# Redistribution of the high/low key and query splits between engines, tile pools and program positions around the start of the attention loop

A Trainium2 kernel in Tile, reviewed for correctness before it was run.

## The reference

~~~python
import jax, jax.numpy as jnp
from jax import lax
import numpy as np
D_MODEL = 1024
BATCH = 1
SEQ = 1024
DEPTH = 1
GRID_W = 64
CTX_LEN = 256
MIX_WIDTH = D_MODEL
POOL_WIDTH = MIX_WIDTH // 2
N_POOL_GROUPS = 4
POOL_GROUP_DIM = POOL_WIDTH // N_POOL_GROUPS
POOL_WINDOWS = (2, 4, 8, 16)
ATTN_WIDTH = MIX_WIDTH - POOL_WIDTH
N_HEADS = 8
HEAD_DIM = ATTN_WIDTH // N_HEADS
NA_KH = 8
NA_KW = 16
NA_QB = 16
NA_KB = 32
NA_NCB = GRID_W // NA_QB
D_FF = 4 * D_MODEL
N_MOD = 6
EPS = 1e-6
kernel_name = 'hybrid_pool_natten_dit_block'
def _rmsnorm(x, g):
    x32 = x.astype(jnp.float32)
    y = x32 * lax.rsqrt(jnp.mean(x32 * x32, axis=-1, keepdims=True) + EPS)
    return (y * g.astype(jnp.float32)).astype(x.dtype)
def _modulate(x, gain, shift, scale):
    return _rmsnorm(x, gain) * (1 + scale) + shift
def _project(h, w_in_l):
    p = h @ w_in_l
    B, L, _ = p.shape
    u = p[..., :POOL_WIDTH]
    q, k, v = jnp.split(p[..., POOL_WIDTH:], 3, axis=-1)
    shp = (B, L, N_HEADS, HEAD_DIM)
    return u, q.reshape(shp), k.reshape(shp), v.reshape(shp)
def _pool_mixer(u, pool_w, pool_scale):
    B, L, _ = u.shape
    u32 = u.reshape(B, L, N_POOL_GROUPS, POOL_GROUP_DIM).astype(jnp.float32)
    cs = jnp.concatenate([jnp.zeros_like(u32[:, :1]), jnp.cumsum(u32, axis=1)], axis=1)
    t = jnp.arange(L)
    diffs = []
    for g, w in enumerate(POOL_WINDOWS):
        lo = w // 2
        hi = w - 1 - lo
        start = jnp.clip(t - lo, 0, L)
        end = jnp.clip(t + hi + 1, 0, L)
        count = (end - start).astype(jnp.float32)[None, :, None]
        diffs.append((cs[:, end, g] - cs[:, start, g]) / count - u32[:, :, g])
    d = jnp.stack(diffs, axis=2).astype(u.dtype)
    y = jnp.einsum('blgc,gcd->blgd', d, pool_w)
    return y.reshape(B, L, POOL_WIDTH) * pool_scale
def _na_column_tables():
    qcol = np.arange(GRID_W).reshape(NA_NCB, NA_QB)
    q_start = np.clip(qcol - NA_KW // 2, 0, GRID_W - NA_KW)
    kc0 = np.clip(np.arange(NA_NCB) * NA_QB - NA_KW // 2, 0, GRID_W - NA_KB)
    col_idx = kc0[:, None] + np.arange(NA_KB)
    kc = col_idx[:, None, :]
    mask = (kc >= q_start[:, :, None]) & (kc < q_start[:, :, None] + NA_KW)
    dc = np.clip(kc - qcol[:, :, None] + NA_KW - 1, 0, 2 * NA_KW - 2)
    return col_idx.astype(np.int32), mask, dc.astype(np.int32)
def _neighbourhood_attention(q, k, v, k_ctx, v_ctx, rpb):
    B, L, H, Dh = q.shape
    rows = L // GRID_W
    kh = min(NA_KH, rows)
    col_np, mask_np, dc_np = _na_column_tables()
    col_idx = jnp.asarray(col_np)
    col_mask = jnp.asarray(mask_np)[:, :, None, :]
    dc_idx = jnp.asarray(dc_np)[:, :, None, :]
    qg = q.reshape(B, rows, GRID_W, H, Dh)
    kg = k.reshape(B, rows, GRID_W, H, Dh)
    vg = v.reshape(B, rows, GRID_W, H, Dh)
    scale = Dh ** -0.5
    n_loc = kh * NA_KB
    def row_block(r):
        rs = jnp.clip(r - kh // 2, 0, rows - kh)
        q_r = lax.dynamic_index_in_dim(qg, r, axis=1, keepdims=False).reshape(B, NA_NCB, NA_QB, H, Dh)
        k_b = lax.dynamic_slice_in_dim(kg, rs, kh, axis=1)[:, :, col_idx]
        v_b = lax.dynamic_slice_in_dim(vg, rs, kh, axis=1)[:, :, col_idx]
        s_loc = jnp.einsum('bnqhd,brnkhd->bhnqrk', q_r, k_b).astype(jnp.float32) * scale
        dr_idx = rs + jnp.arange(kh) - r + (NA_KH - 1)
        bias = rpb[:, dr_idx[None, None, :, None], dc_idx]
        s_loc = jnp.where(col_mask, s_loc + bias.astype(jnp.float32), -jnp.inf)
        s_ctx = jnp.einsum('bnqhd,bkhd->bhnqk', q_r, k_ctx).astype(jnp.float32) * scale
        s = jnp.concatenate([s_loc.reshape(B, H, NA_NCB, NA_QB, n_loc), s_ctx], axis=-1)
        p = jax.nn.softmax(s, axis=-1).astype(v.dtype)
        p_loc = p[..., :n_loc].reshape(B, H, NA_NCB, NA_QB, kh, NA_KB)
        p_ctx = p[..., n_loc:]
        o = (jnp.einsum('bhnqrk,brnkhd->bnqhd', p_loc, v_b)
             + jnp.einsum('bhnqk,bkhd->bnqhd', p_ctx, v_ctx))
        return o.reshape(B, GRID_W, H, Dh)
    out = lax.map(row_block, jnp.arange(rows))
    return jnp.moveaxis(out, 0, 1).reshape(B, L, H * Dh)
def _context_attention(q, k, v):
    B, C, H, Dh = q.shape
    s = jnp.einsum('bqhd,bkhd->bhqk', q, k).astype(jnp.float32) * (Dh ** -0.5)
    p = jax.nn.softmax(s, axis=-1).astype(v.dtype)
    return jnp.einsum('bhqk,bkhd->bqhd', p, v).reshape(B, C, H * Dh)
def _sq_relu_mlp(h, w1, w2):
    return jnp.square(jax.nn.relu(h @ w1)) @ w2
def setup_inputs(seed: int = 0) -> dict:
    key = jax.random.key(seed)
    ks = jax.random.split(key, 17)
    D = D_MODEL
    nrm = jax.random.normal
    return {
        'x': nrm(ks[0], (BATCH, SEQ, D), jnp.float32),
        'c': nrm(ks[1], (BATCH, D), jnp.float32),
        'ctx': nrm(ks[2], (BATCH, CTX_LEN, D), jnp.float32),
        'c_ctx': nrm(ks[3], (D,), jnp.float32),
        'w_mod': nrm(ks[4], (DEPTH, D, N_MOD * D), jnp.float32) * (0.5 * D ** -0.5),
        'b_mod': nrm(ks[5], (DEPTH, N_MOD * D), jnp.float32) * 0.02,
        'g_pre_mix': 1.0 + 0.1 * nrm(ks[6], (DEPTH, D), jnp.float32),
        'g_post_mix': 1.0 + 0.1 * nrm(ks[7], (DEPTH, D), jnp.float32),
        'g_pre_mlp': 1.0 + 0.1 * nrm(ks[8], (DEPTH, D), jnp.float32),
        'g_post_mlp': 1.0 + 0.1 * nrm(ks[9], (DEPTH, D), jnp.float32),
        'w_in': nrm(ks[10], (DEPTH, D, POOL_WIDTH + 3 * ATTN_WIDTH), jnp.float32) * D ** -0.5,
        'pool_w': nrm(ks[11], (DEPTH, N_POOL_GROUPS, POOL_GROUP_DIM, POOL_GROUP_DIM), jnp.float32) * POOL_GROUP_DIM ** -0.5,
        'pool_scale': 1.0 + 0.1 * nrm(ks[12], (DEPTH, POOL_WIDTH), jnp.float32),
        'rpb': 0.1 * nrm(ks[13], (DEPTH, N_HEADS, 2 * NA_KH - 1, 2 * NA_KW - 1), jnp.float32),
        'w_out': nrm(ks[14], (DEPTH, MIX_WIDTH, D), jnp.float32) * MIX_WIDTH ** -0.5,
        'w_mlp_in': nrm(ks[15], (DEPTH, D, D_FF), jnp.float32) * D ** -0.5,
        'w_mlp_out': nrm(ks[16], (DEPTH, D_FF, D), jnp.float32) * D_FF ** -0.5,
    }
def reference(x, c, ctx, c_ctx, w_mod, b_mod, g_pre_mix, g_post_mix, g_pre_mlp, g_post_mlp,
              w_in, pool_w, pool_scale, rpb, w_out, w_mlp_in, w_mlp_out):
    for l in range(DEPTH):
        last = l == DEPTH - 1
        mod_x = (jax.nn.silu(c) @ w_mod[l] + b_mod[l])[:, None, :]
        mod_c = jax.nn.silu(c_ctx) @ w_mod[l] + b_mod[l]
        sh1, sc1, gt1, sh2, sc2, gt2 = jnp.split(mod_x, N_MOD, axis=-1)
        csh1, csc1, cgt1, csh2, csc2, cgt2 = jnp.split(mod_c, N_MOD, axis=-1)
        h_x = _modulate(x, g_pre_mix[l], sh1, sc1)
        h_c = _modulate(ctx, g_pre_mix[l], csh1, csc1)
        u_x, q_x, k_x, v_x = _project(h_x, w_in[l])
        u_c, q_c, k_c, v_c = _project(h_c, w_in[l])
        attn_x = _neighbourhood_attention(q_x, k_x, v_x, k_c, v_c, rpb[l])
        mix_x = jnp.concatenate([_pool_mixer(u_x, pool_w[l], pool_scale[l]), attn_x], axis=-1) @ w_out[l]
        x = x + gt1 * _rmsnorm(mix_x, g_post_mix[l])
        y_x = _sq_relu_mlp(_modulate(x, g_pre_mlp[l], sh2, sc2), w_mlp_in[l], w_mlp_out[l])
        x = x + gt2 * _rmsnorm(y_x, g_post_mlp[l])
        if not last:
            attn_c = _context_attention(q_c, k_c, v_c)
            mix_c = jnp.concatenate([_pool_mixer(u_c, pool_w[l], pool_scale[l]), attn_c], axis=-1) @ w_out[l]
            ctx = ctx + cgt1 * _rmsnorm(mix_c, g_post_mix[l])
            y_c = _sq_relu_mlp(_modulate(ctx, g_pre_mlp[l], csh2, csc2), w_mlp_in[l], w_mlp_out[l])
            ctx = ctx + cgt2 * _rmsnorm(y_c, g_post_mlp[l])
    return x
_drawn_inputs = setup_inputs
def setup_inputs(seed=0):
    import zlib
    import numpy as np
    out = dict(_drawn_inputs(seed))
    spreads = {}
    factors = {'rpb': 8.0}
    for name, (base, spread) in spreads.items():
        noise = np.random.default_rng([zlib.crc32(name.encode()), seed]).standard_normal(out[name].shape)
        drawn = base * np.exp(spread * noise) if base else spread * noise
        out[name] = __import__('jax').numpy.asarray(drawn.astype(out[name].dtype))
    for name, factor in factors.items():
        out[name] = (out[name] * factor).astype(out[name].dtype)
    return out
~~~

## The kernel before

This version passed the check below.

Parts that the change does not touch are left out, as marked.

~~~python
from contextlib import ExitStack, contextmanager
from itertools import chain, islice
import numpy as np
import concourse.bass as bass
import concourse.tile as tile
from concourse import mybir
from concourse.masks import make_identity
from concourse._compat import with_exitstack
F32 = mybir.dt.float32
F32R = mybir.dt.float32r
AF = mybir.ActivationFunctionType
ALU = mybir.AluOpType
PSUM = bass.MemoryType.PSUM
DRAM = bass.MemoryType.DRAM
P = 128
D = 1024
KT = D // P
SEQ = 1024
NT = SEQ // P
CTX = 256
GW = 64
NH = 8
HD = 64
KH, KW = 8, 16
ROWS = SEQ // GW
DFF = 4096
EPS = 1e-6
WINDOWS = (2, 4, 8, 16)
BIG = 3.0e38
QR, QC = 16, 8
NM = GW // QC
NLOC = 3 * P
NKEY = NLOC + CTX
TR, TC = 31, 31
ULEN = QR * TC - 7
# ... lines 36 to 64 left out
def hybrid_block(ctx, tc, x, ctx_in, w_mod, b_mod, gp1, gp2, w_in, pool_w, rpb, w_out, w1, w2, vectors,
# ... lines 66 to 68 left out
    const = ctx.enter_context(tc.tile_pool(name="const", bufs=1))
    wraw = ctx.enter_context(tc.tile_pool(name="wraw", bufs=4))
    whl = ctx.enter_context(tc.tile_pool(name="whl", bufs=8))
    act = ctx.enter_context(tc.tile_pool(name="act", bufs=33))
    small = ctx.enter_context(tc.tile_pool(name="small", bufs=1))
    dram = ctx.enter_context(tc.tile_pool(name="dram", bufs=1, space=DRAM))
    def cst(name, shape, dt=F32):
        return const.tile(shape, dt, tag=name, name=name)
    def sm(name, n, bufs=1):
        return small.tile([P, n], F32, tag=name.split("_")[0], name=name, bufs=bufs)
    def page(name, dt=F32):
        return act.tile([P, 1024], dt, tag="pg", name=name)
    @contextmanager
    def in_order(*engines):
# ... lines 83 to 87 left out
        for i in block.bb.instructions[n:]:
            if i.engine in engines:
                if i.engine in last:
                    tc.add_manual_dep(i, last[i.engine].name,
# ... lines 92 to 138 left out
    def load(name, src):
        raw = wraw.tile([P, 1024], F32, tag="raw", name=f"{name}w")
        nc.sync.dma_start(raw.rearrange("p (a b) -> p a b", b=src.shape[-1]), src)
        return raw
    def high_low(name, raw, factor=1.0):
        hi = whl.tile([P, 1024], F32R, tag="hl", name=f"{name}h")
        lo = whl.tile([P, 1024], F32R, tag="hl", name=f"{name}l")
# ... lines 146 to 151 left out
    def wk(w, k, lo, c, n):
        return w[k // 2][lo][:, (k % 2) * 512 + c : (k % 2) * 512 + c + n]
    def three(ps, ahi, alo, bhi, blo, first, last, more=False):
        nc.tensor.matmul(ps, ahi, bhi, start=first, stop=False, skip_group_check=more)
        nc.tensor.matmul(ps, ahi, blo, start=False, stop=False, skip_group_check=more)
        nc.tensor.matmul(ps, alo, bhi, start=False, stop=last, skip_group_check=more)
    def modulated(tmp, name, src, scale, shift, hi, lo, n, on_act=False, kept=None):
        h = tmp.tile([P, 512], F32, tag="t", name=f"{name}t", bufs=7)[:, :n] if kept is None else kept
# ... lines 160 to 194 left out
    def mod_out(name, acc):
        gates[name] = dram.tile([1, D], F32, tag=f"g{name}", name=f"g{name}")
# ... lines 197 to 203 left out
    ps_t = ctx.enter_context(tc.tile_pool(name="ps_t", bufs=2, space=PSUM))
    def lasting(name):
        return ps_t.tile([P, 512], F32, tag="T", name=name)
    sx = cst("sx", [P, KT])
    a2, s2 = cst("a2", [P, KT]), cst("s2", [P, KT])
    with tc.tile_pool(name="ps1", bufs=6, space=PSUM) as ps1, tc.tile_pool(name="tmp1", bufs=3) as tmp:
        def bank(name):
            if name[:2] == "pm" or name in ("pxt1_0", "pxt0_2", "pxt1_7", "pct2", "pct3"):
                return lasting(name)
            return ps1.tile([P, 512], F32, tag="mm", name=name)
        def once(name, shape):
            return tmp.tile(shape, F32, tag=name, name=name, bufs=1)
        ET = mybir.EngineType
# ... lines 217 to 260 left out
        def turned(pts, ns, ks):
            for k in ks:
                for n in ns:
                    nc.tensor.transpose(pts[k][:, (n % 4) * P : (n % 4 + 1) * P], xn[n][:, k * P : (k + 1) * P], ident)
        def by_bands(copy, h, ks):
            for k in ks:
                if xT[k] is None:
# ... lines 268 to 312 left out
        def mod_kept(q, pm):
            mr = tmp.tile([P, 256], F32, tag="mrow", name=f"mrow{q}", bufs=2)
# ... lines 315 to 321 left out
        def shift_scale(q, mr):
# ... lines 323 to 327 left out
            for v in range(2):
# ... lines 329 to 332 left out
                else:
                    nc.vector.scalar_tensor_tensor(s1[v][:, hs], pv[:, 0, v], -1.0, b_sh[:, hs], mul, sub)
        hx = [[None] * KT for _ in range(2)]
        def latent(b, k):
# ... lines 337 to 351 left out
        def kept_sums(b, j):
            if up[j] is None:
                up[j] = page(f"u{j}")
            nc.scalar.copy(up[j].rearrange("p (r m c) -> p m r c", r=QR, m=NM)[:, 4 * b : 4 * b + 4],
                           pus[b][j].rearrange("p (m r c) -> p m r c", m=4, r=QR))
        def latents(q):
# ... lines 358 to 360 left out
        wu0h, wu0l = (whl.tile([P, 1024], F32R, tag="hl", name=f"wu0{n}") for n in "hl")
# ... lines 362 to 367 left out
        mr = mod_kept(0, pm)
        nc.scalar.copy(wu0h, raw_u[0])
        wgt.append((wu0h, wu0l))
        turned_in(1, (4, 5, 6, 7), (3,))
        shift_scale(0, mr)
        turned_in(1, (4, 5, 6, 7), (2, 7))
        nc.vector.tensor_tensor(wu0l, raw_u[0], wu0h.bitcast(F32), sub)
        latent(0, 0)
        latent(0, 1)
# ... lines 377 to 407 left out
        def stored_sum(name, place, a, b):
            stored[name] = dram.tile([P, 4, 512], F32, tag=f"tok{name}", name=f"tok{name}")
# ... lines 410 to 417 left out
        combined = {(n, of): dram.tile([P, 5, 256], F32, tag=f"w{of}{n}", name=f"w{of}{n}")[:, :4]
# ... lines 419 to 486 left out
        kept_row = dram.tile([P, D], F32, tag="row", name="row")
        def mod_parts(name, c, n):
            accs[name] = mod_begin(name, c, page)
            yield
            for k in range(n):
                mod_add(accs[name], mod_part(name, c, k), sx, k)
                if name == "sh" and k == KT - 1:
                    nc.gpsimd.dma_start(kept_row, accs[name])
                yield
        def column_sums(name, acc, bank):
            nc.scalar.copy(acc[:, :256], mod_sums_of(name, acc, bank))
        def columns_of(name, to):
            nc.gpsimd.dma_start(to, gates[name].rearrange("o (k p) -> p (o k)", p=P))
        scale2 = cst("sc2", [P, KT])
        rest.append(mod_parts("sh", 3, KT))
        rest.append(mod_parts("sc", 4, KT // 2))
        def token_group(ps, w, hk):
            for k in range(KT):
# ... lines 505 to 508 left out
        pwh, pwl = (tmp.tile([P, 512], F32R, tag=f"pw{n}", name=f"pw{n}", bufs=1) for n in "hl")
        dT = []
        def pooled(g, up):
# ... lines 512 to 521 left out
            ed = tmp.tile([P, 16], F32, tag="ed", name=f"ed{g}", bufs=2)
# ... lines 523 to 531 left out
            nc.vector.scalar_tensor_tensor(dp[:, lo : SEQ - hi], cur[:, : SEQ - w + 1], 1.0 / w,
                                           up[:, lo : SEQ - hi], mul, sub)
            nc.vector.tensor_tensor(ed[:, :lo], ed[:, :lo], edg[:, g, :lo], mul)
            nc.vector.tensor_tensor(dp[:, :lo], ed[:, :lo], up[:, :lo], sub)
            if hi:
                nc.vector.tensor_tensor(ed[:, 8 : 8 + hi], ed[:, 8 : 8 + hi], edg[:, g, 8 : 8 + hi], mul)
                nc.vector.tensor_tensor(dp[:, SEQ - hi :], ed[:, 8 : 8 + hi], up[:, SEQ - hi :], sub)
            return dp
        differences = [None] * 4
# ... lines 541 to 545 left out
        def context_keys(j, ks):
            if j not in pkc:
                pkc[j] = bank(f"pkc{j}")
            for k in ks:
# ... lines 550 to 553 left out
        def context_kept(j):
            nc.scalar.copy(kc[:, j], pkc[j][:, :CTX])
            nc.vector.tensor_tensor(kc[:, j], kc[:, j], pkc[j][:, CTX:], add)
        for js, ks in (((0, 1), range(6)), ((0, 1), (6, 7)), ((2, 3), range(KT))):
# ... lines 558 to 581 left out
        def pool_mixed(g):
            mp = mix["A11"][g] = wraw.tile([P, 1024], F32R, tag="raw", name=f"mix0_{g}")
# ... lines 584 to 595 left out
        with tc.issue_after(last[ET.DVE]), tc.issue_after(last[ET.Activation]):
            for i in range(2):
                ps = bank(f"pvc{i}")
                token_group(ps, wgt, ctx_tok(i))
                nc.scalar.copy(vcp[:, i * 512 : (i + 1) * 512], ps)
                if i == 0:
                    difference(1)
# ... lines 603 to 609 left out
        def token_raw(name):
            raw = [tmp.tile([P, 512], F32, tag="t", name=f"{name}r{i}", bufs=7) for i in range(4)]
# ... lines 612 to 627 left out
        def pair_split(i):
            n, of = pairs[i]
            scale = 1.0 if of == "K" else -HD ** -0.5
            weights[n, of] = high_low(f"w{of}{n}", raws.pop(i), scale if n == "B11" else -scale)
        rows = [("sc", 4, k) for k in range(4, KT)] + [("a", 2, k) for k in range(KT)]
        def row_load(i):
            raws[rows[i]] = mod_part(*rows[i])
        def row_sum(i):
            name, _, k = rows[i]
            if name not in accs:
                accs[name] = mod_begin(name, 2, page)
            mod_add(accs[name], raws.pop(rows[i]), sx, k)
# ... lines 640 to 645 left out
        def fetch(n=1):
            for get, _, i in islice(loads, n):
                get(i)
        def use(step):
            for _, put, i in islice(uses, len(plan[step + 1]) if step + 1 < len(plan) else 0):
                put(i)
                fetch()
        def seventh(ps, j, a, w, begin):
            hi, lo = w
            for k in range(4):
                o = k * 256 + j * P
                three(ps, hi[:, o : o + P], lo[:, o : o + P], *rows_of[a][k], begin and k == 0, k == 3, more=not begin)
        vp = [page(f"v{i}") for i in range(4)]
        sraw = {}
        for n, m in enumerate((4, 5, 6, 7, 0, 1, 2, 3)):
            ps = bank(f"pv{m}")
            token_group(ps, wgt, lat_tok(m // 4, m % 4))
            nc.scalar.copy(vp[m // 2][:, (m % 2) * 512 : (m % 2) * 512 + 512], ps)
            with in_order(ET.SP) as loaded:
                background(2 if n < 3 else 1 if n < 7 else 0)
# ... lines 666 to 692 left out
        def tables(j):
            if j < 2:
                tabs.append([page(f"tab{j}{e}") for e in range(2)])
                for t in tabs[j]:
                    nc.gpsimd.memset(t[:, NLOC:NKEY], 0.0)
            u = wraw.tile([P, 1024], F32, tag="raw", name="U0w") if j == 0 else page(f"U{j}")
            u = u.rearrange("p (e t) -> p e t", e=2)
            for e in range(2):
                base = rpb.offset + (2 * j + e) * TR * TC
                nc.sync.dma_start(u[:, e, :ULEN], bass.AP(tensor=rpb.tensor, offset=base,
                                                                 ap=[[TC, QR], [1, QC], [1, ULEN]]))
            yield
            for e in range(2):
                uv = u[:, e, : QR * TC].rearrange("p (r c) -> p r c", c=TC)
                t = tabs[j % 2][e]
                for a, o in ((1, 0), (0, NKEY)):
                    for i in range(3):
                        nc.gpsimd.tensor_tensor(
                            t[:, o + i * P : o + (i + 1) * P].rearrange("p (r c) -> p r c", c=QC),
                            msk[0][:, a, i], uv[:, :, i * QC : (i + 1) * QC], sub)
                    yield
        kT, qT = [None] * 4, [[None] * 2 for _ in range(4)]
        kparts, qparts, kcs = [None] * 4, {}, []
        def apart(src, hi, lo, pool):
            if pool:
                nc.gpsimd.tensor_copy(hi, src)
                nc.gpsimd.tensor_tensor(lo, src, hi.bitcast(F32), sub)
            else:
                split(src, hi, lo)
        def part_page(name, spare):
            return whl.tile([P, 1024], F32R, tag="hl", name=name) if spare else page(name, F32R)
        def key_parts(j, b, spare=False, pool=False):
            if kparts[j] is None:
                kparts[j] = [part_page(f"kP{j}{n}", spare) for n in "hl"]
            bs = slice(b * 512, b * 512 + 512)
            apart(kT[j][:, bs], kparts[j][0][:, bs], kparts[j][1][:, bs], pool)
        def query_parts(j, b, spare=False, pool=False):
            t = part_page(f"qP{j}_{b}", spare)
            qparts[j, b] = t[:, :512], t[:, 512:]
            apart(qT[j][b], *qparts[j, b], pool)
        by_tile = lambda t: t.rearrange("p (m t) -> p m t", t=P)
        query = lambda j, b: by_tile(qT[j][b])[:, :, ::-1]
        def result(of, j, b):
            if of == "K":
                if kT[j] is None:
                    kT[j] = page(f"kT{j}")
                return kT[j][:, b * 512 : (b + 1) * 512]
            if qT[j][b] is None:
                i = j - j % 2
                qp = page(f"q{b}_{i}")
                qT[i][b], qT[i + 1][b] = qp[:, :512], qp[:, 512:]
# ... lines 744 to 746 left out
        def kept_product(name, of, j, src):
# ... lines 748 to 750 left out
            if name == "P1":
                nc.scalar.copy(out(0, 1), src)
            elif name == "P2":
                nc.scalar.copy(out(0, 0), src)
            elif name == "P6":
                nc.vector.tensor_tensor(out(0, 1), src, out(0, 1), add)
            elif name == "P5":
                nc.vector.tensor_tensor(out(2, 1), out(0, 1), src, sub)
            elif name == "P3":
                nc.vector.tensor_tensor(out(2, 0), src, out(0, 1), sub)
            elif name == "P7":
                nc.vector.tensor_tensor(out(2, 1), out(2, 1), src, sub)
            else:
                nc.vector.tensor_tensor(out(0, 1), src, out(0, 1), sub)
        def half_product(name, of, j, banks):
            a, w = operand[name]
            seventh(banks[j], j, a, weights[w, of], name not in ("P2", "P3", "P4"))
        products = [(n, of) for n in ("P1", "P2", "P6", "P5", "P3") for of in "KQ"] + [("P7", "K"), ("P4", "K")]
        pool_order.__exit__(None, None, None)
        with in_order(ET.PE, ET.Pool, ET.Activation, ET.DVE, ET.SP) as pooling:
            banks = {of: [bank(f"p{of}{j}") for j in range(2)] for of in "KQ"}
            use(-1)
            for step, (n, of, j) in enumerate([(n, of, j) for n, of in products for j in range(2)]):
                half_product(n, of, j, banks[of])
                use(step)
                if step in (5, 9, 17):
                    name = {5: "S1", 9: "S4", 17: "S3"}[step]
                    parts = token_operand(name, sraw[name])
                if step in (5, 7, 9, 11, 17, 19):
                    next(parts)
                    next(parts)
                if step in (7, 11):
                    name = {7: "S4", 11: "S3"}[step]
                    sraw[name] = token_raw(name)
                if step == 14:
                    mask_page()
                if step == 20:
                    for _ in tables(0):
                        pass
                if step in (21, 22):
                    for g in range(2):
                        pool_mixed(2 * (step - 21) + g)
                kept_product(n, of, j, banks[of][j])
                if step == 10:
                    kcs += [page(f"kc{n}", F32R) for n in "hl"]
                    split(kcp, *kcs)
                if step == 20:
                    key_parts(0, 0)
                if step == 22:
                    query_parts(0, 0, True)
    with (
        tc.tile_pool(name="ps_s", bufs=2, space=PSUM) as ps_s,
        tc.tile_pool(name="ps_o", bufs=1, space=PSUM) as ps_o,
        tc.tile_pool(name="att", bufs=1) as att,
    ):
        bank = lasting
        units = [(j, m) for j in range(4) for m in range(NM)]
        probs, least, sums, shares, turns, turned, fifths, heads = {}, {}, {}, {}, {}, {}, {}, {}
        pa, pz = (ps_o.tile([P, 512], F32, tag=n, name=n) for n in ("pa", "pz"))
        sides = (pa[:, 256:448], pz[:, :192])
        def scores(i):
            j, m = units[i]
            inner = 0 < m < NM - 1
            n = NKEY if inner else 4 * P
            o = 1 if m == 0 else 0
            q = qparts[j, m // 4]
            ck = [a[:, j * CTX : (j + 1) * CTX] for a in kcs]
            cols = slice((m % 4) * P, (m % 4 + 1) * P)
            heads = [slice(e * HD, (e + 1) * HD) for e in range(2)]
            S = [ps_s.tile([P, 1024], F32, tag="S", name=f"S{j}_{m}_{e}") for e in range(2)]
            ts = slice((m - 1) * P, (m + 2) * P) if inner else slice((m + o - 1) * P, (m + o + 1) * P)
# ... lines 822 to 829 left out
            for e in range(2):
                t = tabs[j % 2][e]
                sp = att.tile([P, NKEY], F32, tag="sp", name=f"sp{j}_{m}_{e}", bufs=6)[:, :n]
# ... lines 833 to 852 left out
        def share(i):
            ri = sm(f"ri_{i}", 2, 3)
            nc.vector.reciprocal(ri, sums[i])
            shares[i] = att.tile([P, P], F32, tag="ri", name=f"rb{i}", bufs=2)
            (nc.gpsimd if i < N - 1 else nc.vector).tensor_copy(
                shares[i].rearrange("p (e t) -> p e t", e=2),
                ri.rearrange("p (e o) -> p e o", o=1).to_broadcast([P, 2, HD]))
# ... lines 860 to 874 left out
        def fifth_kept(i):
            n = (3 if 0 < units[i][1] < NM - 1 else 1) * HD
            fifths[i] = att.tile([P, 384], F32, tag="px", name=f"px{i}", bufs=4).rearrange("p (h t) -> p h t", h=2)
            for h in range(2):
                nc.scalar.copy(fifths[i][:, h, :n], sides[h][:, :n])
        def turn_kept(i, h, copy):
            if h == 0:
                turns[i] = page(f"pt{i}").rearrange("p (e i t) -> p e i t", e=2, i=4)
            copy(turns[i].rearrange("p e i t -> p (e i) t")[:, :, h * HD : (h + 1) * HD],
                 turned[i][h].rearrange("p (a t) -> p a t", a=8))
        def values(i):
# ... lines 886 to 906 left out
        N = len(units)
        kks = (0, 1, 2, 3)
        raw_o, wo = {}, {}
        LOADS, HALVES = (16, 20, 26, 28), (None, None, None, None, 32, 33, 33, 34)
        lows = []
        def high(src, hi, lo, pool=False):
            if pool:
                apart(src, hi, lo, True)
                return
            nc.scalar.copy(hi, src)
            lows.append(lambda: nc.vector.tensor_tensor(lo, src, hi.bitcast(F32), sub))
        def low():
            while lows:
                lows.pop(0)()
        def mixed_split(j, pool=False):
            mp = mix["A12"][j] = page(f"mix0_{4 + j}", F32R)
            high(heads[j][:, :512], mp[:, :512], mp[:, 512:], pool)
        def weight_split(n, pool=False):
            kk, cs = kks[n // 2], slice(n % 2 * 512, n % 2 * 512 + 512)
            if n % 2 == 0:
                wo[kk] = [whl.tile([P, 1024], F32R, tag="hl", name=f"wo0_{kk}{x}") for x in "hl"]
            hi, lo = wo[kk]
            high(raw_o[0, kk][:, cs], hi[:, cs], lo[:, cs], pool)
        def weight_load(h, kk):
            raw_o[h, kk] = page(f"wor{h}_{kk}")
# ... lines 932 to 934 left out
        def out_sums(ps, a, w, t, begin):
            for k in range(4):
                mp = mix[a][k]
                three(ps, mp[:, t * P : (t + 1) * P], mp[:, 512 + t * P : 512 + (t + 1) * P],
                      wk(w, k, 0, 0, 512), wk(w, k, 1, 0, 512), begin and k == 0, k == 3, more=not begin)
        def out_kept(h, t, ps, jk):
            hs = slice(h * 512, (h + 1) * 512)
            if t not in mp1:
                mp1[t] = page(f"mp1_{t}")
            mean_square(jk, ps, ssm[h][:, t : t + 1])
            nc.vector.tensor_tensor(mp1[t][:, hs], ps, G1[:, hs], mul)
        def out_operand(name, k, src):
            mp = mix[name][k] = page(f"{name}_{k}", F32R)
            split(src, mp[:, :512], mp[:, 512:])
        def halves_of(name):
            both = [page(f"{name}{i}") for i in range(2)]
            return [both[t // 2][:, (t % 2) * 512 : (t % 2) * 512 + 512] for t in range(4)]
        both = [page(f"ss{i}") for i in range(2)]
        sa2 = [both[k // 2][:, (k % 2) * 512 : (k % 2) * 512 + 512] for k in range(4)]
        s3, s1a = [p[:, :512] for p in pools], [p[:, 512:] for p in pools]
        def out_load(name, row, col, pool=None):
            raw = page(name) if pool is None else pool.tile([P, 1024], F32, tag="raw", name=name)
            nc.sync.dma_start(halved(raw), out_block(row, col))
            return raw
        halved = lambda t: t.rearrange("p (a f) -> p a f", a=2)
        out_block = lambda kk, col: pair(w_out, kk, col * 512, 512)
        first_pool = in_order(ET.Pool)
        first_pool.__enter__()
        last_queries = [bank(f"pqv{j}") for j in range(2)]
        with in_order(ET.PE, ET.Activation, ET.DVE, ET.SP) as projected:
            def last_query(n, j):
                half_product(n, "Q", j, last_queries)
                kept_product(n, "Q", j, last_queries[j])
            key_parts(0, 1)
            key_parts(1, 0, True)
            query_parts(1, 0, True)
            last_query("P7", 0)
            key_parts(1, 1)
            last_query("P7", 1)
            key_parts(2, 0, True)
            query_parts(2, 0)
            table = [None] + [tables(j) for j in (1, 2, 3)]
            built = lambda j: next(table[j])
            out_of = lambda n: mod_out(n, accs[n])
            jobs = {0: [(built, 1), (key_parts, 2, 1)], 1: [(built, 1)], 2: [(built, 1)], 3: [(built, 1)], 4: [(built, 1)],
                    5: [(out_of, "a")], 6: [(out_of, "sc")], 7: [(query_parts, 1, 1, True, True)],
                    8: [(mixed_split, 0, True)], 9: [(built, 2), (out_of, "sh")],
                    10: [(columns_of, "sc", scale2), (built, 2)], 12: [(columns_of, "sh", s2), (built, 2)],
                    13: [(built, 2), (built, 2)], 14: [(query_parts, 3, 0, False, True)],
                    16: [(mixed_split, 1, True)], 17: [(query_parts, 2, 1, True, True)],
                    18: [(built, 3), (key_parts, 3, 0, False, True)], 20: [(built, 3), (built, 3)],
                    21: [(built, 3), (built, 3)], 22: [(key_parts, 3, 1, False, True)], 24: [(mixed_split, 2, True)],
                    25: [(query_parts, 3, 1, False, True)], 26: [(weight_split, 0, True)], 28: [(weight_split, 1, True)],
                    29: [(weight_split, 2, True)], 30: [(weight_split, 3, True)]}
            for i in range(N + 4):
                if i in LOADS:
                    weight_load(0, kks[LOADS.index(i)])
                if i == N:
                    t1 = [out_load(f"to1_{kk}w", kk, 1) for kk in (0, 1)]
                    b22 = [out_load(f"bo22_{kk}w", kk, 1) for kk in (2, 3)]
                    t3 = [out_load(f"to3_{kk}w", kk, 1) for kk in (2, 3)]
                    for to, kk in zip(t1, (0, 1)):
                        add_to(halved(to), out_block(kk, 0))
                if i == N - 2:
                    G1 = gate_page("a")
                if i > 3:
                    weighed(i - 4)
# ... lines 1002 to 1006 left out
                if i == 0:
                    gain = mod_gain(gp1, att.tile([P, 256], F32, tag="gp", name="gpa"), nc.sync)
# ... lines 1009 to 1012 left out
                if i == 5:
                    column_sums("sc", accs["sc"], rest_of_bank)
                if i == 8:
                    column_sums("sh", accs["sh"], rest_of_bank)
# ... lines 1017 to 1032 left out
                if i < N:
                    scores(i)
                    for f, *args in jobs.get(i, ()):
                        f(*args)
                else:
                    t = i - N
                    if t == 0:
                        x, s1 = [], halves_of("so1_")
                    if t % 2 == 0:
                        xs = ps_s.tile([P, 1024], F32, tag="S", name=f"pox{t}")
                        x += [xs[:, :512], xs[:, 512:]]
                    out_sums(x[t], "A11", wo, t, True)
                    nc.scalar.copy(s1[t], x[t])
                if 1 < i <= N + 1:
                    turn(i - 2)
                    fifth_kept(i - 2)
                if i < N:
                    exps(i, 0)
                if 1 < i <= N + 1:
                    turn_kept(i - 2, 0, nc.scalar.copy)
                if i < N:
                    exps(i, 1)
                if 1 < i <= N + 1:
                    turn_kept(i - 2, 1, nc.vector.tensor_copy)
                if i < 2:
                    last_query("P4", i)
                if i == N:
                    share(i - 1)
                if 2 < i <= N + 2:
                    values(i - 3)
                if i == 1:
                    query_parts(0, 1)
                if i > N:
                    out_operand("S1", i - N - 1, s1a[i - N - 1])
            low()
            for t in range(4):
                out_sums(x[t], "A12", [wo[2], wo[3]], t, False)
            t2 = [out_load(f"to2_{kk}w", kk, 1, wraw) for kk in (2, 3)]
            t4 = [out_load(f"to4_{kk}w", kk, 0, wraw) for kk in (2, 3)]
            for i in range(2):
                add_to(t2[i], t1[i])
            add_to(heads[3][:, :512], sa2[3])
            for i in range(2):
                add_to(halved(t3[i]), out_block(i, 1))
# ... lines 1077 to 1080 left out
            junk = lambda t: att.tile([P, NKEY], F32, tag="sp", name=f"jo0_{t}", bufs=6)[:, :512]
# ... lines 1082 to 1090 left out
    with tc.tile_pool(name="ps2", bufs=6, space=PSUM) as ps2:
      def bank(name):
          if name[:3] == "phv" or name in ("poz_0", "poz_1") or name[:2] in ("px", "py") and name[-2:] in ("_3", "_7"):
              return lasting(name)
          return ps2.tile([P, 512], F32, tag="mm", name=name)
      with ExitStack() as tmp2:
        tmp = tmp2.enter_context(tc.tile_pool(name="tmp2", bufs=4))
        out_weights = lambda name, raw: [high_low(f"{name}_{i}", r) for i, r in enumerate(raw)]
        def out_junk(h, t):
            return tmp.tile([P, 512], F32, tag="t", name=f"jo{h}_{t}")
        def out_less(h, t, a, b):
            c = tmp.tile([P, 512], F32, tag="z", name=f"co{h}_{t}", bufs=7)
            nc.vector.tensor_tensor(c, a, b, sub)
            return c
        def out_square(h, t, c):
            mean_square(out_junk(h, t), c, ssm[h][:, t : t + 1])
        def out_gated(h, t, c):
            if t not in mp1:
                mp1[t] = page(f"mp1_{t}")
            hs = slice(h * 512, (h + 1) * 512)
# ... lines 1111 to 1116 left out
        x1d = [dram.tile([P, D], F32, tag=f"x1_{t}", name=f"x1_{t}") for t in range(NT)]
# ... lines 1118 to 1123 left out
        def row_added(t):
            xt = rows[t]
            nc.vector.scalar_tensor_tensor(xt, mp1[t], root[t], xt, mul, add)
            nc.gpsimd.dma_start(x1d[t], xt)
            if t < 4:
                row_squared(t)
# ... lines 1130 to 1139 left out
        with tc.issue_after(projected[ET.DVE]), tc.issue_after(projected[ET.Activation]), in_order(ET.Activation, ET.DVE) as added:
# ... lines 1141 to 1143 left out
            for k in range(4):
                out_operand("S4", k, heads[k][:, :512])
                if k == 1:
                    nc.scalar.copy(s5[0], z[0])
            for k in range(4):
                out_operand("S3", k, s3[k])
                if k < 3:
                    nc.scalar.copy(s5[k + 1], z[k + 1])
            wb22 = out_weights("bo22", b22)
            for t in range(4):
                out_operand("A22", t, heads[t][:, 512:])
                nc.vector.tensor_tensor(u2[t], y[t], u2[t], add)
                nc.vector.tensor_tensor(s5[t], u2[t], s5[t], sub)
            wt3 = out_weights("to3", t3)
            for t in range(4):
                row_load(t)
                out_sums(z[t], "S4", wb22, t, False)
            v = out_bank_sums("pov", "S3", wt3)
            c = {}
# ... lines 1163 to 1229 left out
        def last_product():
            for t in range(2):
                out_sums(v[t], "A22", wt4, t, False)
            first_less(4)
            more()
# ... lines 1235 to 1237 left out
            more()
            out_sums(v[2], "A22", wt4, 2, False)
            pts = transposed(0, 1)
            first_less(6)
            gate_steps(1, 6)
            pair_made(1, pts)
            more()
            out_sums(v[3], "A22", wt4, 3, False)
            pts = transposed(0, 2)
            first_less(7)
# ... lines 1248 to 1307 left out
        NF = DFF // P
        NPAIR = NF // 2
        EARLY, SPILLED = 10, 6
        hidd = {n: [dram.tile([P, 1024], F32, tag=f"hd{n}_{g}", name=f"hd{n}_{g}") for g in range(NPAIR // 2)]
                for n in ("A11", "A12", "A22", "S1", "S2", "S3", "S4")}
        s1d = [dram.tile([P, 512], F32, tag=f"s1_{p}", name=f"s1_{p}") for p in range(SPILLED)]
        NG = NPAIR // 2
        blocks = lambda v: v.rearrange("p (a f) -> p a f", a=4)
        def weight_parts(p, which):
# ... lines 1317 to 1324 left out
            def combined(n, x, y, op):
                made[n] = blocks(tmp.tile([P, 512], F32, tag="t", name=f"{n}_{p}"))
                nc.vector.tensor_tensor(made[n], x, y, op)
            for n in which:
                if n == "S2":
                    combined("S1", a[1, 0], a[1, 1], add)
                    combined("S2", made["S1"], a[0, 0], sub)
                elif n == "S3":
                    combined("S3", a[0, 0], a[1, 0], sub)
                elif n == "S4":
                    combined("S4", made["S2"], a[0, 1], sub)
                k = {"A11": (0, 0), "A12": (0, 1), "A22": (1, 1)}.get(n)
                src = a[k] if k else made[n]
                w = whl.tile([P, 1024], F32R, tag="hl", name=f"wp{n}_{p}")
                step_split(src, blocks(w[:, :512]), blocks(w[:, 512:]), -1.0 if n in ("A12", "A22") else 1.0)
                yield w
        def product(ps, w, name, begin):
            for k in range(4):
                hi, lo = (t[:, (k % 2) * 512 : (k % 2) * 512 + 512] for t in tok[name, k // 2])
                three(ps, w[:, k * P : (k + 1) * P], w[:, 512 + k * P : 512 + (k + 1) * P], hi, lo,
                      begin and k == 0, k == 3, more=not begin)
        def part(name):
            return tmp.tile([P, 512], F32, tag="z", name=name, bufs=7)
# ... lines 1348 to 1375 left out
        def more():
            ready.extend(islice(coming_parts, 1))
        def step(ps, name, begin):
            more()
            product(ps, ready.pop(0), name, begin)
            flush()
        def first_kept(p, x):
# ... lines 1383 to 1385 left out
            else:
                s1 = part(f"s1_{p}")
            nc.scalar.copy(s1, x)
            if p < SPILLED:
                nc.scalar.dma_start(s1d[p], s1)
            return s1
        def first_sum(p):
            x = bank(f"phx{p}")
            step(x, "B11", True)
            return x, first_kept(p, x)
        def second_kept(p, x):
# ... lines 1397 to 1407 left out
        def second_sum(p, x):
            step(x, "B21", False)
            return second_kept(p, x)
        def combine_hidden(p, r11, r21, r22, sa, sb):
            nc.vector.tensor_tensor(sa[:, :512], r21, r22, add)
            nc.vector.tensor_tensor(sb[:, :512], r11, r21, sub)
            nc.vector.tensor_tensor(sa[:, 512:], sa[:, :512], r11, sub)
            defer(keep, "S1", p, sa[:, :512])
            defer(keep, "S3", p, sb[:, :512])
            defer(keep, "S2", p, sa[:, 512:])
        def combine_last(p, r12, sa, sb):
            nc.vector.tensor_tensor(sb[:, 512:], r12, sa[:, 512:], sub)
            defer(keep, "S4", p, sb[:, 512:])
        spilled = []
        def reload(p):
            spilled.append(part(f"u2_{p}"))
            nc.sync.dma_start(spilled[-1], s1d[p])
        def block_pair(p, ahead, final=False):
            sa, sb = page(f"sa{p}"), page(f"sb{p}")
            if p < EARLY:
# ... lines 1428 to 1435 left out
            y = bank(f"phy{p}")
            step(y, "T2", True)
            nc.vector.tensor_tensor(u2, y, s1, add)
            z = bank(f"phz{p}")
# ... lines 1440 to 1485 left out
        def wcols(name, i, h, g):
            return columns(wraw.tile([P, 1024], F32, tag="raw", name=f"{name}_{g}"), i, h, g)
# ... lines 1488 to 1491 left out
        def hidden(name, g, early=False):
            if early:
                r = wraw.tile([P, 1024], F32, tag="raw", name=f"hr{name}_{g}")
            else:
                r = tmp.tile([P, 1024], F32, tag="h", name=f"hr{name}_{g}", bufs=4)
# ... lines 1497 to 1522 left out
        AHEAD = 3
# ... lines 1524 to 1571 left out
        with tc.issue_after(first[ET.PE]), in_order(ET.PE, ET.Activation, ET.DVE, ET.SP):
            block_pair(NPAIR - 1, prepare, final=True)
            tmp2.close()
            tmp = tmp2.enter_context(tc.tile_pool(name="tmp3", bufs=4))
# ... lines 1576 to 1580 left out
            def token_sums(ps, t, groups, first, last, more):
                n = 2 * len(groups)
                for j in range(n):
                    a, w = groups[j // 2]
                    o = (j % 2) * 512
                    three(ps[t], a[0][:, o + t * P : o + (t + 1) * P], a[1][:, o + t * P : o + (t + 1) * P],
                          w[0][:, o : o + 512], w[1][:, o : o + 512], first and j == 0, last and j == n - 1, more=more)
            def group(ps, name, g, more=False, last=False):
                prepare()
                for t in range(4):
# ... lines 1591 to 1596 left out
            def gated(m, h, src, root=False):
                jk = tmp.tile([P, 512], F32, tag="t", name=f"jy{h}_{m}", bufs=3)
# ... lines 1599 to 1610 left out
            def finish(m, h, src, xt, cuts, more=None):
                if more is not None:
                    c = tmp.tile([P, 512], F32, tag="t", name=f"c{m}", bufs=3)
# ... lines 1614 to 1666 left out
            for m in range(4):
                xts[m] = wraw.tile([P, 1024], F32, tag="raw", name=f"xo{m}")
# ... lines 1669 to 1679 left out
_OUT = ((1, SEQ, D), "float32")
def kernel(x, c, ctx, c_ctx, w_mod, b_mod, g_pre_mix, g_post_mix, g_pre_mlp, g_post_mlp,
# ... lines 1682 to 1696 left out
    args = [nc.dram_tensor(f"in_{n}", a.shape, mybir.dt.from_np(a.dtype), kind="ExternalInput").ap()
            for n, a in ins.items()]
    args.append(nc.dram_tensor("out_0", (SEQ, D), F32, kind="ExternalOutput").ap())
# ... lines 1700 to 1704 left out
~~~

## The change

The change shortens the stretch between the end of the K/Q products and the first attention scores by moving splits that are needed late out of it. Head pair 0's key parts move into the `whl` ring, and head pair 1's move to pages and into the jobs of iteration 0. Head pair 2's key parts and first query parts are made after the first exponentials. A new `"lo"` mode of `apart` puts the rounded copy on the Scalar engine and the residual subtraction on GpSimd, which relieves the Vector engine.

~~~diff
--- before.py
+++ after.py
@@ -713,13 +713,13 @@
                     yield
         kT, qT = [None] * 4, [[None] * 2 for _ in range(4)]
         kparts, qparts, kcs = [None] * 4, {}, []
         def apart(src, hi, lo, pool):
-            if pool:
-                nc.gpsimd.tensor_copy(hi, src)
-                nc.gpsimd.tensor_tensor(lo, src, hi.bitcast(F32), sub)
-            else:
+            if not pool:
                 split(src, hi, lo)
+                return
+            (nc.scalar.copy if pool == "lo" else nc.gpsimd.tensor_copy)(hi, src)
+            nc.gpsimd.tensor_tensor(lo, src, hi.bitcast(F32), sub)
         def part_page(name, spare):
             return whl.tile([P, 1024], F32R, tag="hl", name=name) if spare else page(name, F32R)
         def key_parts(j, b, spare=False, pool=False):
             if kparts[j] is None:
@@ -793,12 +793,10 @@
                 kept_product(n, of, j, banks[of][j])
                 if step == 10:
                     kcs += [page(f"kc{n}", F32R) for n in "hl"]
                     split(kcp, *kcs)
-                if step == 20:
-                    key_parts(0, 0)
                 if step == 22:
-                    query_parts(0, 0, True)
+                    key_parts(0, 0, True)
     with (
         tc.tile_pool(name="ps_s", bufs=2, space=PSUM) as ps_s,
         tc.tile_pool(name="ps_o", bufs=1, space=PSUM) as ps_o,
         tc.tile_pool(name="att", bufs=1) as att,
@@ -964,21 +962,18 @@
         with in_order(ET.PE, ET.Activation, ET.DVE, ET.SP) as projected:
             def last_query(n, j):
                 half_product(n, "Q", j, last_queries)
                 kept_product(n, "Q", j, last_queries[j])
+            query_parts(0, 0, True)
             key_parts(0, 1)
-            key_parts(1, 0, True)
-            query_parts(1, 0, True)
+            query_parts(1, 0, True, True)
             last_query("P7", 0)
-            key_parts(1, 1)
             last_query("P7", 1)
-            key_parts(2, 0, True)
-            query_parts(2, 0)
             table = [None] + [tables(j) for j in (1, 2, 3)]
             built = lambda j: next(table[j])
             out_of = lambda n: mod_out(n, accs[n])
-            jobs = {0: [(built, 1), (key_parts, 2, 1)], 1: [(built, 1)], 2: [(built, 1)], 3: [(built, 1)], 4: [(built, 1)],
-                    5: [(out_of, "a")], 6: [(out_of, "sc")], 7: [(query_parts, 1, 1, True, True)],
+            jobs = {0: [(built, 1), (key_parts, 1, 0), (key_parts, 1, 1)], 1: [(built, 1)], 2: [(built, 1)], 3: [(built, 1)],
+                    4: [(built, 1)], 5: [(out_of, "a")], 6: [(out_of, "sc")], 7: [(query_parts, 1, 1, True, True)],
                     8: [(mixed_split, 0, True)], 9: [(built, 2), (out_of, "sh")],
                     10: [(columns_of, "sc", scale2), (built, 2)], 12: [(columns_of, "sh", s2), (built, 2)],
                     13: [(built, 2), (built, 2)], 14: [(query_parts, 3, 0, False, True)],
                     16: [(mixed_split, 1, True)], 17: [(query_parts, 2, 1, True, True)],
@@ -1051,8 +1046,12 @@
                 if 1 < i <= N + 1:
                     turn_kept(i - 2, 0, nc.scalar.copy)
                 if i < N:
                     exps(i, 1)
+                if i == 0:
+                    key_parts(2, 0, True, "lo")
+                    key_parts(2, 1, True, "lo")
+                    query_parts(2, 0, False, "lo")
                 if 1 < i <= N + 1:
                     turn_kept(i - 2, 1, nc.vector.tensor_copy)
                 if i < 2:
                     last_query("P4", i)
~~~

## The check

The check is the build for the chip, then a run in the instruction-level simulator with its race detector on. The run must end, and the outputs must be finite and agree with the reference within bounds. The ways it can end:

A. it passes
B. a data race: two accesses to the same memory (SBUF, PSUM or DRAM) that nothing orders, a PSUM bank conflict among them
C. a semaphore race: a wait that different increments can meet, or an increment or clear that is not ordered with a wait and can change what the wait sees
D. deadlock or hang: instructions wait on each other for ever, whether the build finds the cycle, the simulator stops, or the run times out
E. NaN or inf turns up in an output or on the way
F. wrong values: finite, but they differ from the reference by more than the check allows
G. a read of memory that was never written or still holds another tile's data, or an access out of bounds
H. the build refuses the kernel: no space, an operand or instruction that the hardware rules do not allow, or a check of the builder such as low-precision accumulation
I. the chip stops the program with an error

## The review, before the run

The main risk is slots. `whl` has 8, the `pg` ring has 33, and `in_order` pins PE, ACT, DVE, SP and Pool to program order. A first write that needs a slot released by a later instruction could therefore deadlock at build.

**`whl`, in code order.**
- At step 22 the last uses are still ahead for the P4-K, P7-Q and P4-Q weights, two tiles each, so at most 6 are live. P7-K had its last matmul at step 21.
- `key_parts(0, 0, True)` adds 2, giving 8. This fits with nothing spare.
- After step 23 P4-K is released (6). `query_parts(0, 0, True)` makes 7 and `query_parts(1, 0, True, True)` makes 8.
- The two `last_query("P7", j)` calls release P7-Q (6). `key_parts(2, 0, True, "lo")` at i = 0 makes 8, and `key_parts(2, 1, ...)` reuses those tiles.
- The two `last_query("P4", i)` calls return to 6. qP0_0 dies after `scores(3)` and kP0 after `scores(7)`, which precedes the job at 7 that writes qP1_1.
- Later users (qP2_1 at 17, `wo` from 26) meet no more live tiles than before.

The old version also reached exactly 8 twice, which supports the count of unfinished weights.

**`pg`, compared with the passing version.**
- Steps 20 to 23 hold two fewer pages, since kP0 is no longer there.
- At the first `built(1)`, the old code held kP0 (2), qP2_0, kT2, kT3 and the three new table pages. The new code holds kT1, kT2, kT3 and the same three.
- `key_parts(1, 0)` then adds 2, which equals the old peak. kT1 and kT2 are released before or around qP2_0. After i = 0 the totals match up to i = 7.
- From i = 8 to 15 the new version holds two more pages, because kP1 lives until `scores(15)`.
- The old peak near i = 20 carries a third head page, a second `mix0` page, two `wor` pages and U3, none of which is live at i = 15. Against those, i = 15 has only qP2_0 extra, so it stays about four below a count that fitted. With U2 and q0_2 live around i = 10 to 13 there is still room.

Some page users sit in omitted lines, so this stretch and the full ring at step 22 deserve the least trust.

**Data readiness.**
- kT[0] first half is final at P2 (step 4) and its second half at P4-K (step 22). `key_parts(0, 1)` comes after the products.
- kT[1] second half is final at step 23 and is split at i = 0. kT[2] is final at step 20.
- qT[0][0] and qT[1][0] come from P2-Q, and qT[2][0] from P3-Q.
- The first consumers are `scores(0)`, `scores(8)` and `scores(16)`, each traced after its operands exist. Both halves of every key tile are written before use.

**Engine order.** In `"lo"` mode Pool waits for ACT's `hi`, which comes earlier in program order. The Pool order is qP1_0, the table-1 memsets, the kP2 and qP2_0 residuals, then the table-1 arithmetic. Nothing earlier waits on something later.

**Synchronisation.** All new accesses are to Tile-managed SBUF tiles, so Tile generates the ACT-to-Pool and Pool-to-PE waits. No PSUM bank, DMA or manual semaphore is touched. GpSimd reads only SBUF, consistent with its lack of PSUM access on the Trainium skill's PSUM page.

**Dtypes and arguments.** An ACT copy into F32R is already used in `high`, and the Pool subtraction through `hi.bitcast(F32)` is the old pool path. In `key_parts(2, 0, True, "lo")` and `query_parts(2, 0, False, "lo")` the positional arguments bind correctly. The remaining `True` callers still take `nc.gpsimd.tensor_copy`.

**Numerics.** The same rounded value and residual are formed, only on other engines.

Chances: A 88, B 1, C 1, D 5, E 0.5, F 1.5, G 1, H 1.5, I 0.5.

Forecast: A

## The result

The version passed the check. It also gave the right result on a Trainium2 chip.

## An earlier try

An earlier version of this change deadlocked:

~~~text
DeadlockException: Deadlock detected!
Tile f2_3518 (needed by I-3519, InstTensorTensor from kernel.py::903) is waiting for a slot of tag 'pg' of pool 'act' (bufs=33); all of that tag's slots are held by U3_3404, f0_2352, f1_2948, kP2h_2611, kP2l_2612, kP3h_3407, kP3l_3408, kT3_1869, kch_1800, kcl_1801, mix0_4_2693, mix0_5_3262, msk_1889, pt17_3504, q1_2_1891, qP3_0_3120, ss0_2086, ss1_2087, tab00_1996, tab01_1997, tab10_2149, tab11_2150, v0_1182, v1_1183, v2_1184, v3_1185, vc_1057, wor0_0_3235, wor0_1_3516, y0_1334, y1_1380, y2_1430, y3_1470.
If the tiles on a line above must be live at the same time, raise bufs= for their tag or give some of them another tag.
  line 1697, in kernel: with tile.TileContext(nc) as tc:
~~~

From that version to this one:

~~~diff
--- before.py
+++ after.py
@@ -958,31 +958,31 @@
         out_block = lambda kk, col: pair(w_out, kk, col * 512, 512)
         first_pool = in_order(ET.Pool)
         first_pool.__enter__()
         last_queries = [bank(f"pqv{j}") for j in range(2)]
         with in_order(ET.PE, ET.Activation, ET.DVE, ET.SP) as projected:
             def last_query(n, j):
                 half_product(n, "Q", j, last_queries)
                 kept_product(n, "Q", j, last_queries[j])
             query_parts(0, 0, True)
+            key_parts(0, 1)
             query_parts(1, 0, True, True)
             last_query("P7", 0)
-            key_parts(0, 1)
             last_query("P7", 1)
             table = [None] + [tables(j) for j in (1, 2, 3)]
             built = lambda j: next(table[j])
             out_of = lambda n: mod_out(n, accs[n])
-            jobs = {0: [(built, 1), (key_parts, 1, 0, True), (key_parts, 1, 1)], 1: [(built, 1)], 2: [(built, 1)], 3: [(built, 1)], 4: [(built, 1)],
-                    5: [(out_of, "a")], 6: [(out_of, "sc")], 7: [(key_parts,2,0,False,True),(key_parts,2,1,False,True),(query_parts, 1, 1, True, True)],
-                    8: [(mixed_split, 0, True),(query_parts,2,0,False,True)], 9: [(built, 2), (out_of, "sh")],
+            jobs = {0: [(built, 1), (key_parts, 1, 0), (key_parts, 1, 1)], 1: [(built, 1)], 2: [(built, 1)], 3: [(built, 1)],
+                    4: [(built, 1)], 5: [(out_of, "a")], 6: [(out_of, "sc")], 7: [(query_parts, 1, 1, True, True)],
+                    8: [(mixed_split, 0, True)], 9: [(built, 2), (out_of, "sh")],
                     10: [(columns_of, "sc", scale2), (built, 2)], 12: [(columns_of, "sh", s2), (built, 2)],
                     13: [(built, 2), (built, 2)], 14: [(query_parts, 3, 0, False, True)],
-                    16: [(mixed_split, 1, True)], 17: [(key_parts,2,0,False,True),(key_parts,2,1,False,True),(query_parts, 2, 1, True, True)],
+                    16: [(mixed_split, 1, True)], 17: [(query_parts, 2, 1, True, True)],
                     18: [(built, 3), (key_parts, 3, 0, False, True)], 20: [(built, 3), (built, 3)],
                     21: [(built, 3), (built, 3)], 22: [(key_parts, 3, 1, False, True)], 24: [(mixed_split, 2, True)],
                     25: [(query_parts, 3, 1, False, True)], 26: [(weight_split, 0, True)], 28: [(weight_split, 1, True)],
                     29: [(weight_split, 2, True)], 30: [(weight_split, 3, True)]}
             for i in range(N + 4):
                 if i in LOADS:
                     weight_load(0, kks[LOADS.index(i)])
                 if i == N:
                     t1 = [out_load(f"to1_{kk}w", kk, 1) for kk in (0, 1)]
@@ -1042,19 +1042,21 @@
                     turn(i - 2)
                     fifth_kept(i - 2)
                 if i < N:
                     exps(i, 0)
                 if 1 < i <= N + 1:
                     turn_kept(i - 2, 0, nc.scalar.copy)
                 if i < N:
                     exps(i, 1)
                 if i == 0:
-                    pass
+                    key_parts(2, 0, True, "lo")
+                    key_parts(2, 1, True, "lo")
+                    query_parts(2, 0, False, "lo")
                 if 1 < i <= N + 1:
                     turn_kept(i - 2, 1, nc.vector.tensor_copy)
                 if i < 2:
                     last_query("P4", i)
                 if i == N:
                     share(i - 1)
                 if 2 < i <= N + 2:
                     values(i - 3)
                 if i == 1:
~~~

## Which parts matter

Each of these was run through the same check:

- the change without its part at lines 717 to 722 (from `if pool:`) of the kernel before: passed the check
- the change without its part at lines 797 to 800 (from `if step == 20:`) of the kernel before: passed the check

## Why

The riskiest place is slot supply. Order between accesses comes from Tile. Tile also assigns the slots, but it does not promise that one is free in time: inside `in_order`, a first write can wait for a release that lies later in the code.

**`act` ring, 33 slots.** The earlier try shows the slip. It made pair 2's key parts as pages with `(key_parts,2,0,False,True)` in the jobs of trip 7, and wrote them again in trip 17. The message lists exactly 33 holders, among them `kP2h_2611` and `kP2l_2612`, while `f2_3518` wants one more.

- In code order, `pt17` is made by `turn_kept(17)` in trip 19. `wor0_1` is made at the head of trip 20, because `LOADS[1]` is 20.
- The waiter therefore sits after that load. The next call that fits is `weighed(i - 4)` for unit 16, which is pair 2, block 0; this is inferred from the names.
- `scores(20)`, also pair 2, stands later in trip 20. The last scores of pair 2 come in trip 23. The key parts are thus released only after the waiter.
- `U3`, another holder, is consumed by `built(3)` in the jobs of trips 20 and 21, also after the waiter. Which engine closes the cycle is not settled.

The present version writes the same parts with `key_parts(2, 0, True, "lo")`. `True` selects `whl`, so two names leave that list: 31 holders, and `f2` makes 32. In exchange, pair 1's key parts moved to pages with `(key_parts, 1, 0), (key_parts, 1, 1)`. Their last reader is `scores(15)`, so they are gone before trip 20. The ring is charged while it has room. Changing the third argument of `key_parts(2, 0, True, "lo")` from `True` to `False` would put the two pages back at trip 20 (not run in exactly this form).

**`whl` ring, 8 slots.** By the printed uses, `key_parts(0, 0, True)` at step 22 joins the weights of P4-K, P7-Q and P4-Q: 6 + 2 = 8. The last K product frees two. `query_parts(0, 0, True)` and `query_parts(1, 0, True, True)` refill them. Both `last_query("P7", j)` calls come before `key_parts(2, 0, True, "lo")`, which makes 8 again, and `last_query("P4", i)` comes after it. Putting that key split before the P7 queries would ask for 10 slots with the release behind the request (not run).

**What the part runs decide.** Without lines 797 to 800, `kP0` goes back to pages at step 20, and the first query part is written both at step 22 and at the head of the next block. It still passes, so early trips can hold two more pages. Without lines 717 to 722, `"lo"` is merely truthy and both steps run on GpSimd. That also passes, so correctness does not hang on the Scalar copy.

**Order and values in `"lo"` mode.** `nc.scalar.copy` writes `hi`, then `nc.gpsimd.tensor_tensor(lo, src, hi.bitcast(F32), sub)` reads it. Tile orders the two through the tile. The residual is taken from the value actually stored, so the pair still represents `src`. The sources are complete: `last_query` writes only query results, all K products are traced in the previous block, and so is P3-Q, which writes `out(2, 0)`, the source of pair 2's first query parts.

**Not settled.** No run isolates the placement of pair 2's key parts from the other edits between the two versions. The exact number of spare pages in each trip is not shown, nor is any gain in time.

## On a chip

The version gave the right result on a Trainium2 chip, so the values are confirmed there. The pass does not show whether the added GpSimd residuals cost time against Vector instructions: the Trainium skill's page "SBUF — State Buffer" says the two share a port pair under an exclusive lock, and no timing is shown.

## The review in hindsight

The forecast was right. The deciding step was treating slots as the main risk, counting `whl` in code order and comparing the pages with the version that passed, trip range by trip range. The `whl` count put `key_parts(2, 0, True, "lo")` between the P7 and P4 queries with its release already made. The page count found that the extra cost falls in trips 8 to 15.

Its description of the peak, "a third head page, a second `mix0` page, two `wor` pages and U3", matches the earlier try's holder list and its waiter `f2`. It saw that pair 1's pages end at `scores(15)`, before that peak.

The places it trusted least, the pages of trips 8 to 15 and the full ring at step 22, held. The run without lines 797 to 800 tests neither: its two extra pages live from step 20 to trip 7, and it puts one tile fewer into `whl` at step 22.

## What to carry to other kernels

When a change moves tiles between two rings, compare live ranges with each ring's tightest moment. Two pages that die before the peak passed here, while an earlier try that kept two others alive across it deadlocked. At every first write, count the slots held and check that the release needed stands earlier in the code when engines are pinned to program order. Read a deadlock's holder list as a live-set: find the tiles whose last reader stands after the waiter and ask which could live in another ring.
